# A change to a kernel

A Trainium2 kernel in Tile. Each change is traced through the code before it is run; then its result is given, and at the end why.

## The inputs

From the reference program:

~~~python
D_MODEL = 1024
BATCH = 1
SEQ = 1024
DEPTH = 1
DEC_BATCH = 8
DEC_SEQ = 1
PAST_LEN = 4096
PAGE_SIZE = 128
MIX_WIDTH = D_MODEL
MLA_HEADS = 8
MLA_HEAD_DIM = 64
ROPE_DIM = 32
KV_LORA = D_MODEL // 4
ATTN_WIDTH = MLA_HEADS * MLA_HEAD_DIM
CONV_CH = MIX_WIDTH - ATTN_WIDTH
CONV_K = 31
CONV_STATE = CONV_K - 1
MEM_TOKENS = 256
MEM_HEADS = 4
MEM_HEAD_DIM = D_MODEL // MEM_HEADS
D_FF = 4 * D_MODEL
Q_BLOCK = 128
ROPE_BASE = 10000.0
LN_EPS = 1e-5
ALPHA = (2.0 * DEPTH) ** 0.25
BETA = (8.0 * DEPTH) ** -0.25
Q_COLS = MLA_HEADS * (MLA_HEAD_DIM + ROPE_DIM)
IN_COLS = Q_COLS + KV_LORA + ROPE_DIM + 2 * CONV_CH
MLA_SCALE = (MLA_HEAD_DIM + ROPE_DIM) ** -0.5
MEM_SCALE = MEM_HEAD_DIM ** -0.5
kernel_name = 'hymba_mla_conformer_deepnorm_decoder_step'
_first_inputs = setup_inputs
_narrow_inputs = setup_inputs
~~~

The reference program's inputs, by name, type and shape:

~~~text
x_prompt: float32 [1, 1024, 1024]
x_sample: float32 [8, 1, 1024]
cache_ckv: float32 [1, 320, 128, 256]
cache_krope: float32 [1, 320, 128, 32]
state_conv: float32 [1, 8, 30, 512]
cache_mem_k: float32 [1, 8, 256, 4, 256]
cache_mem_v: float32 [1, 8, 256, 4, 256]
page_table: int32 [8, 32]
mem_prompt: float32 [1, 256, 1024]
w_in: float32 [1, 1024, 2080]
kv_norm_g: float32 [1, 256]
w_uk: float32 [1, 256, 8, 64]
w_uv: float32 [1, 256, 8, 64]
conv_w: float32 [1, 31, 512]
conv_b: float32 [1, 512]
conv_ln_g: float32 [1, 512]
conv_ln_b: float32 [1, 512]
w_o: float32 [1, 1024, 1024]
ln1_g: float32 [1, 1024]
ln1_b: float32 [1, 1024]
w_xq: float32 [1, 1024, 1024]
w_xk: float32 [1, 1024, 1024]
w_xv: float32 [1, 1024, 1024]
w_xo: float32 [1, 1024, 1024]
ln2_g: float32 [1, 1024]
ln2_b: float32 [1, 1024]
w_up: float32 [1, 1024, 4096]
w_down: float32 [1, 4096, 1024]
ln3_g: float32 [1, 1024]
ln3_b: float32 [1, 1024]
~~~

## The kernel

This version passes the check below. Parts that the changes do not touch are left out, as marked.

~~~python
from contextlib import ExitStack
import numpy as np
import concourse.bass as bass
import concourse.tile as tile
from concourse import bass_isa, mybir
from concourse._compat import with_exitstack
F32 = mybir.dt.float32
F32R = mybir.dt.float32r
BF16 = mybir.dt.bfloat16
I32 = mybir.dt.int32
AF = mybir.ActivationFunctionType
ALU = mybir.AluOpType
# ... lines 13 to 15 left out
P = 128
D = 1024
KD = D // P
S = 1024
NTL = S // P
DB = 8
NT = S + DB
CH = NT // 3
H = 8
HD = 64
RD = 32
QD = HD + RD
LAT = 256
CC = 512
NCT = CC // P
# ... lines 31 to 33 left out
MHD = 256
FF = 4096
NF = FF // P
# ... lines 37 to 51 left out
HT = NT // 2
TCH = ((0, 252), (252, HT))
NPAIR = NF // 2
KG = 2
NBLOCK = 2
# ... lines 57 to 96 left out
def decoder_step(ctx: ExitStack, tc: tile.TileContext, I: dict, O: dict):
    nc = tc.nc
    V, A, G, T = nc.vector, nc.scalar, nc.gpsimd, nc.tensor
    def pool(name, bufs=1, side="left", space=None):
# ... lines 101 to 105 left out
    class Banks:
# ... lines 107 to 109 left out
        def tile(self, shape, dtype, tag, name):
            b = self.of[tag].pop(0)
            self.of[tag].append(b)
            bank_order.remove(b)
            bank_order.append(b)
            return bank_pool.tile(shape, dtype, tag=f"bank{b}", bufs=1, name=name)
    def ff(ap):
        return ap.bitcast(F32)
    def cast(eng, dst, src):
        if eng == "a":
            return A.copy(dst, src)
        if eng == "v":
            return V.tensor_copy(dst, src)
        return G.tensor_scalar(dst, src, 1.0, 1.0, op0=ALU.mult, op1=ALU.mult)
    def lows(eng, dst, src, hi):
        return (V if eng == "v" else G).tensor_tensor(dst, src, ff(hi), op=ALU.subtract)
# ... lines 126 to 131 left out
    SP = 32
    def sample_rows(pool_, XH, XL):
        xs = pool_.tile([P, KD, SP + DB], F32R, name="xs")
        G.memset(ff(xs), 0.0)
        V.tensor_copy(xs[:, :, 0:DB], XH[:, :, S:NT])
        V.tensor_copy(xs[:, :, SP:], XL[:, :, S:NT])
        return xs
    def mm2(out, l, rh, rl, start, stop):
        T.matmul(out[:SP + DB], l, rh, start=start, stop=False)
        T.matmul(out[:SP + DB], l, rl, start=False, stop=stop)
    kp = ctx.enter_context(pool("const"))
    ident = kp.tile([P, P], F32, name="ident")
    nc.sync.dma_start(ident, I["k_ident"])
# ... lines 145 to 168 left out
    with ExitStack() as c1:
# ... lines 170 to 175 left out
        def to_T(src, rows, dh, dl, c0, he="a", le="v"):
# ... lines 177 to 189 left out
        utail, usn = mix[:CONV_S, 2, :CC], mix[SP:SP + DB, 2, :CC]
        wp = c1.enter_context(pool("w1", side="right"))
        WCOL = LAT + RD
        def load_w(cols, apart=False):
            parts, c = [], 0
            for a, n in cols:
                parts.append((c, a, n))
                c += n
            raws, hs_, ls_ = [], [], []
            for g in range(2):
                raws.append(wp.tile([P, 4, WCOL], F32, tag="raw", bufs=2, name="wraw"))
                hs_.append(wp.tile([P, 4, WCOL], F32R, tag="wh", bufs=4, name="wh"))
                ls_.append(wp.tile([P, 4, WCOL], F32R, tag="wl", bufs=4, name="wl"))
            for ps_ in [[p] for p in reversed(parts)] if apart else [parts]:
                for g in range(2):
                    for c, a, n in ps_:
                        nc.sync.dma_start(
                            raws[g][:, :, c:c + n],
                            I["w_in"][0, g * 512:(g + 1) * 512, a:a + n].rearrange("(k p) c -> p k c", p=P))
# ... lines 209 to 214 left out
        def load_x(tiles):
            for i in tiles:
                rows = P if i < NTL else DB
                xin = p0.tile([P, D], F32, tag="xin", bufs=4, name="xin")
                src = I["x_prompt"][0, i * P:(i + 1) * P, :] if i < NTL else I["x_sample"].rearrange("b t d -> (b t) d")
                nc.sync.dma_start(xin[:rows], src)
                to_T(xin, rows, XH, XL, i * P)
        def small_loads():
            for n, nm in enumerate(("conv_b", "conv_ln_g", "conv_ln_b")):
                nc.sync.dma_start(cvec[:, n, :], I[nm].rearrange("o (c p) -> p (o c)", p=P))
            nc.sync.dma_start(rope.rearrange("p a b c -> p (a b c)"), I["k_rope"])
            nc.sync.dma_start(kvg, I["kv_norm_g"].rearrange("o c -> (o c)").partition_broadcast(P))
            poff = p0.tile([P, 5], F32, name="poff")
            nc.sync.dma_start(poff, I["k_poff"])
            pexp = p0.tile([NPG, P], F32, name="pexp")
            nc.sync.dma_start(pexp, I["k_pexp"])
            pti = p0.tile([NPG, DB], I32, name="pti")
            nc.sync.dma_start(pti, I["page_table"].rearrange("b g -> g b"))
# ... lines 233 to 239 left out
            nc.sync.dma_start(cwn, I["conv_w"].rearrange("o k c -> (o k) c"))
# ... lines 241 to 244 left out
            stn = I["state_conv"].rearrange("o b k c -> (o b k) c")
# ... lines 246 to 262 left out
        for ct in range(NCT):
            wh, wl = w_next if ct == 0 else glu_w(ct)
            u = up.tile([P, CK - 1 + NT], F32, tag="u", bufs=4, name="u")
            us_.append(u)
            V.memset(u[:, 0:CK - 1], 0.0)
            for c in range(3):
# ... lines 269 to 273 left out
                for dst, w0 in ((pb, P), (pa, 0)):
                    for k in range(KD):
                        mm3(dst, wh(k, slice(w0, w0 + P)), wl(k, slice(w0, w0 + P)), XH[:, k, cols], XL[:, k, cols],
                            k == 0, k == KD - 1)
                sg = wp.tile([P, CH], F32, tag="tmp", bufs=2, name="sg")
# ... lines 279 to 291 left out
        nc.sync.dma_start(O["new_conv_s"][0, :, 0:CK - 2, :], I["state_conv"][0, :, 1:CK - 1, :])
# ... lines 293 to 306 left out
        xs = sample_rows(wp, XH, XL)
        wh, wl = load_w([(C0, LAT + RD)])
        for i in range(NTL + 1):
            rows, c0 = (P, i * P) if i < NTL else (DB, S)
            dst = cn[:, i, :] if i < NTL else cs
# ... lines 312 to 318 left out
            if i == NTL:
                ts = wp.tile([P, WCOL], F32, tag="tmp", bufs=2, name="ts")
                A.copy(ts[:DB], t[SP:SP + DB])
                V.tensor_tensor(ts[:DB], t[:DB], ts[:DB], op=ALU.add)
                t = ts
            sq = wp.tile([P, LAT], F32, tag="tmp", bufs=2, name="sq")
            ss = wp.tile([P, 1], F32, tag="ss", bufs=2, name="ss")
            A.activation(sq[:rows], t[:rows, 0:LAT], AF.Square, accum_out=ss[:rows])
            r = rstd_of(wp, ss[:rows], rows, 1.0 / LAT, "rs")
            A.copy(dst[:rows, LAT:], t[:rows, LAT:])
            V.scalar_tensor_tensor(dst[:rows, 0:LAT], t[:rows, 0:LAT], r[:rows], kvg[:rows], op0=ALU.mult, op1=ALU.mult)
            tmp = wp.tile([P, 1, RD], F32, tag="rt", bufs=2, name="rt")
            rotate(G, dst[:rows, None, LAT:], 1, tmp[:rows], rows, i)
            if i < NTL:
                nc.sync.dma_start(O["new_ckv_p"][0, 0, c0:c0 + P, :], dst[:, 0:LAT])
                nc.sync.dma_start(O["new_krope_p"][0, 0, c0:c0 + P, :], dst[:, LAT:])
            else:
                nc.sync.dma_start(O["new_ckv_s"][0, :, 0, :], dst[:, 0:LAT])
                nc.sync.dma_start(O["new_krope_s"][0, :, 0, :], dst[:, LAT:])
        for un in range(3):
            wh, wl = load_w([(un * 256, 256)])
            for i in range(NTL + 1):
                rows, c0 = (P, i * P) if i < NTL else (DB, S)
                dst = qn[:, i, :] if i < NTL else qs
# ... lines 343 to 350 left out
                A.copy(dst[:rows, cols], t[:rows] if i < NTL else t[SP:SP + DB])
                if i == NTL:
                    V.tensor_tensor(dst[:, cols], t[:DB], dst[:, cols], op=ALU.add)
                if un == 2:
                    tmp = wp.tile([P, H, RD], F32, tag="tmp", bufs=2, name="rtq")
                    rotate(V, dst[:rows].rearrange("p (h c) -> p h c", c=QD)[:, :, HD:], H, tmp[:rows], rows, i)
        for ct, u in enumerate(us_):
            cut = (512, 512, 256, 256)[ct]
            if cut:
                acc = mixC[:, ct, 0:cut]
                G.tensor_scalar(acc, u[:, 0:cut], convw[:, ct, 0:1], cvec[:, 0, ct:ct + 1], op0=ALU.mult, op1=ALU.add)
                for j in range(1, CK):
                    w = wp.tile([P, S // 2], F32, tag="tap", bufs=2, name="tap")
# ... lines 364 to 374 left out
        rows, c0 = (P, i * P) if i < NTL else (DB, S)
# ... lines 376 to 394 left out
    with ExitStack() as c3:
# ... lines 396 to 398 left out
        nc.sync.dma_start(mf, I["k_mask"])
        def lat_weights(nm):
            raw = ap_.tile([P, 2, H * HD], F32, tag="pr", bufs=5, name=nm + "raw")
            nc.sync.dma_start(raw, I[nm].rearrange("o (k p) h d -> p (o k) (h d)", p=P))
            wh = ap_.tile([P, 2, H * HD], F32R, name=nm + "h")
            wl = ap_.tile([P, 2, H * HD], F32R, name=nm + "l")
            split(wh, wl, raw, "p", "v")
# ... lines 406 to 430 left out
        def values(h4):
            v = ap_.tile([P, NTL, 4, 2, HD], F32R, tag="vhl", bufs=1, name="vhl")
            hc = slice(h4 * 4 * HD, (h4 + 1) * 4 * HD)
            for i in range(NTL):
                t = ps.tile([P, 4, HD], F32, tag="pv", name="tv")
                tf = t.rearrange("p a b -> p (a b)")
                for k in range(2):
                    ic = slice(i * P, (i + 1) * P)
                    mm3(tf, LH[:, k, ic], LL[:, k, ic], uvh[:, k, hc], uvl[:, k, hc], k == 0, k == 1)
                split(v[:, i, :, 0, :], v[:, i, :, 1, :], t)
            vhl[h4] = v
        def keys(h):
            for g in range(2):
                t = ps.tile([P, 512], F32, tag="pv", name="tk")
                cols = slice(g * 512, (g + 1) * 512)
                hc = slice(h * HD, (h + 2) * HD)
                for k in range(2):
                    mm3(t, ukh[:, k, hc], ukl[:, k, hc], LH[:, k, cols], LL[:, k, cols], k == 0, k == 1)
# ... lines 449 to 464 left out
        def scores(h, i):
# ... lines 466 to 473 left out
            for b in range(nbk):
# ... lines 475 to 482 left out
                scs.append((sc, n))
# ... lines 484 to 495 left out
        def weights(h, i):
# ... lines 497 to 520 left out
            if i % 4 == 3:
                o = os_.pop((h, g))
                dst = mixA[(h % 2) * HD:(h % 2 + 1) * HD, h // 2, g * 512:(g + 1) * 512]
                mla_end.append(A.copy(dst, o[HD:]))
                V.tensor_tensor(dst, o[:HD], dst, op=ALU.add)
# ... lines 526 to 554 left out
    with ExitStack() as c2:
# ... lines 556 to 562 left out
        ckv = I["cache_ckv"].rearrange("o n (s t) l -> (o n s) (t l)", t=8)
        krc = I["cache_krope"].rearrange("o n (s t) r -> (o n s) (t r)", t=32)
# ... lines 565 to 568 left out
        def gather_part(b, c):
            raw = (dp if b % 2 else ra).tile([P, 8, LAT], F32, tag="raw", bufs=4 + (b % 2 == 0), name="craw")
            G.indirect_dma_start(raw.rearrange("p t l -> p (t l)"), None, ckv,
                                 bass.IndirectOffsetOnAxis(ap=idx[:, b, c:c + 1], axis=0))
            raws.setdefault(b, []).append(raw)
# ... lines 574 to 577 left out
        nc.sync.dma_start(uk, I["w_uk"].rearrange("o (k p) h d -> p (o k) (h d)", p=P))
# ... lines 579 to 607 left out
        nc.sync.dma_start(summ, I["k_summ"])
# ... lines 609 to 723 left out
                on = dp.tile([P, 2, H], F32, tag="on", bufs=2, name="on")
# ... lines 725 to 730 left out
        def memory_in():
            for m in range(2):
                for g in range(2):
                    xin = pm.tile([P, 512], F32, tag="kwl", bufs=3, name="min")
                    nc.sync.dma_start(xin, I["mem_prompt"][0, m * P:(m + 1) * P, g * 512:(g + 1) * 512])
# ... lines 736 to 739 left out
        def memory_kv(h, wname, oname):
            acc = ps.tile([P, 2, MHD], F32, tag="mk", name="mk")
            for q in range(4):
                raw = pm.tile([P, 2, MHD], F32, tag="kwl", bufs=3, name="kraw")
                wh = pm.tile([P, 2, MHD], F32R, tag="kwh", bufs=2, name="kwh")
                nc.sync.dma_start(raw, I[wname][0, q * 256:(q + 1) * 256, h * MHD:(h + 1) * MHD]
                                  .rearrange("(k p) c -> p k c", p=P))
                wl = pm.tile([P, 2, MHD], F32R, tag="kwl", bufs=3, name="kwl")
                split(wh, wl, raw, "p", "v")
# ... lines 749 to 771 left out
        with tc.manual_schedule(engines={mybir.EngineType.PE}):
            for n in range(len(halves) + 3):
# ... lines 774 to 783 left out
                if n >= 3:
                    v = values(*halves[n - 3])
                    if next(v, ends) is not ends:
                        ends.append(v)
                if 1 <= n <= len(halves) and halves[n - 1][1]:
                    soft.append(softmax(halves[n - 1][0]))
# ... lines 790 to 800 left out
    spill = ctx.enter_context(tc.tile_pool(name="spill", bufs=1, space=DRAM))
    X1 = spill.tile([NT, D], F32, name="X1")
    X2 = spill.tile([NT, D], F32, name="X2")
# ... lines 804 to 809 left out
    def load_square(wp, nm, hp=None, **slot):
        out, last = [], {}
        whs = hp.tile([P, KD, D], F32R, name=f"{nm}h", **slot) if hp else None
        for k in range(KD):
            raw = wp.tile([P, D], F32, tag=f"l{k + 1}", name=f"{nm}r{k}")
            nc.sync.dma_start(raw, I[nm][0, k * P:(k + 1) * P, :])
            wh = whs[:, k] if hp else wp.tile([P, D], F32R, name=f"{nm}h{k}")
            wl = wp.tile([P, D], F32R, tag=f"l{k}", name=f"{nm}l{k}")
            last.update(split(wh, wl, raw, "pa"[k % 2], "v"))
            out.append((wh, wl))
# ... lines 820 to 825 left out
    def load_gb(pl, n):
        gb = pl.tile([P, 2, D], F32, name=f"gb{n}")
        for j, s in enumerate("gb"):
            nc.sync.dma_start(gb[:, j, :], I[f"ln{n}_{s}"].rearrange("o c -> (o c)").partition_broadcast(P))
        return gb
    def normalise(dst, src, mv, r, gb, rows, cols=slice(0, D)):
        V.scalar_tensor_tensor(dst, src, mv[:rows, 0:1], gb[:rows, 0, cols], op0=ALU.subtract, op1=ALU.mult)
        V.scalar_tensor_tensor(dst, dst, r[:rows], gb[:rows, 1, cols], op0=ALU.mult, op1=ALU.add)
# ... lines 834 to 846 left out
    def project_norm(ps, pl, wts, last, residual, gb, keep, order, npre, first, mid):
        def product(tiles):
# ... lines 849 to 853 left out
            for i in tiles:
                x = pl.tile([P, D], F32, tag="x", bufs=3, name="x")
                nc.sync.dma_start(x[:tile_cols(i)[0]], residual(i))
                rs.append(x)
                acc.append([ps.tile([P, 512], F32, tag="mm", name="po") for _ in range(2)])
# ... lines 859 to 868 left out
            for i, x, ts in zip(tiles, rs, acc):
                rows, _ = tile_cols(i)
                for n, t in enumerate(ts):
                    cols = slice(n * 512, (n + 1) * 512)
                    V.scalar_tensor_tensor(x[:rows, cols], x[:rows, cols], ALPHA, t[:rows], op0=ALU.mult, op1=ALU.add)
                    if i == NTL:
                        V.tensor_tensor(x[:rows, cols], x[:rows, cols], t[SP:SP + DB], op=ALU.add)
# ... lines 876 to 891 left out
    def x_in(i):
        return I["x_prompt"][0, i * P:(i + 1) * P, :] if i < NTL else I["x_sample"].rearrange("b t d -> (b t) d")
    with ExitStack() as c4:
        ps = Banks(mm=6, tr=2)
        wp = c4.enter_context(pool("wo", side="left"))
# ... lines 897 to 899 left out
        def sample_mix():
            uv = pl.tile([P, 2, H * HD], F32, tag="x", bufs=3, name="uvn")
            nc.sync.dma_start(uv, I["w_uv"].rearrange("o (k p) h d -> p (o k) (h d)", p=P))
# ... lines 903 to 914 left out
        with tc.issue_after(tail["pa"].ins), tc.issue_after(tail["pv"].ins):
            for i in range(3):
                split_mix(i)
            wts, last = load_square(wp, "w_o")
# ... lines 919 to 924 left out
        def load_xq(h):
            xp = xqs[h % 2]
            wh, wl = xp.tile([P, KD, 256], F32R, tag="wh", name="xwh"), []
            for g in range(2):
                ks = slice(NCT * g, NCT * g + NCT)
                raw = (xqs[1] if h else wp).tile([P, NCT, 256], F32, tag="raw" if h else "l8", name="xwr")
                nc.sync.dma_start(raw, I["w_xq"][0, g * 512:(g + 1) * 512, h * 256:(h + 1) * 256]
                                  .rearrange("(k p) c -> p k c", p=P))
                wl.append(xp.tile([P, NCT, 256], F32R, tag=f"l{g}", name="xwl"))
                split(wh[:, ks], wl[g], raw, "p", "v")
            return wh, wl
        xws = []
        project_norm(ps, pl, wts, last, x_in, gb, X1, ORD4, 3, None, lambda: (sample_mix(), xws.append(load_xq(0))))
# ... lines 938 to 967 left out
    with ExitStack() as c5:
        ps = Banks(mm=4, sq=1, qb=2, tr=1)
        ks = c5.enter_context(pool("ks", side="right"))
        xqs.append(c5.enter_context(pool("wxq2", side="right")))
        q2ab = mp.tile([P, 4, 2, NT], F32R, tag="m", name="q2ab")
        def sample_scores(h):
# ... lines 974 to 978 left out
            for g in range(4):
                kt = ks.tile([P, 2, 2, MHD], F32, tag="kt", bufs=3, name="kt")
                for j in range(2):
                    nc.sync.dma_start(kt[:, j], I["cache_mem_k"][0, 2 * g + j, :, h, :].rearrange("(m p) d -> p m d", p=P))
# ... lines 983 to 992 left out
        for h in range(MH):
            qh, qlo = (q2ab[:, 2 * h + j] if h < 2 else qx.tile([P, 2, NT], F32R, name=f"q2{j}{h}") for j in range(2))
            Q2.append((qh, qlo))
# ... lines 996 to 1013 left out
    with ExitStack() as c6:
# ... lines 1015 to 1043 left out
        def sample_values(b):
            if b == 0:
                acc.extend(ps.tile([64, 512], F32, tag="oa", name="oa") for _ in range(2))
            for m in range(2):
                w = pz[:, b, m].rearrange("p a h b -> p (a h b)")
                for n in range(2):
                    vr = pl.tile([P, 512], F32, tag="vsr", bufs=3, name="vsr")
                    nc.sync.dma_start(vr, I["cache_mem_v"][0, b, m * P:(m + 1) * P, 2 * n:2 * n + 2].rearrange("p h d -> p (h d)"))
                    vh = pl.tile([P, 512], F32R, tag="vsh", bufs=3, name="vsh")
                    vl = pl.tile([P, 512], F32R, tag="vsl", bufs=3, name="vsl")
                    split(vh, vl, vr, "p", "v")
                    T.matmul(acc[n], w, vh, start=(b == 0 and m == 0), stop=False)
                    T.matmul(acc[n], w, vl, start=False, stop=(b == DB - 1 and m == 1))
        for h in range(MH):
            kh, kl, vh, vl = kv
            qh, qlo = Q2[h]
            for g in range(2):
                pth = pl.tile([P, 2, 512], F32R, tag="pxh", bufs=2, name="pxh")
                ptl = pl.tile([P, 2, 512], F32R, tag="pxl", bufs=2, name="pxl")
                for ii in range(2):
                    sc = ps.tile([P, 2, MT], F32, tag="sc", name="scx")
                    for j in range(2):
                        i = 4 * g + 2 * ii + j
                        for e in range(2):
                            ic = slice(i * P, (i + 1) * P)
                            mm3(sc[:, j, :], qh[:, e, ic], qlo[:, e, ic], kh[:, e, :], kl[:, e, :], e == 0, e == 1)
                    nm = pl.tile([P, 2], F32, tag="nm", bufs=4, name="nmx")
                    V.reduce_max(nm, sc, axis=AX.X, negate=True)
                    pr = pl.tile([P, 2, MT], F32, tag="prx", bufs=3, name="prx")
                    sm = pl.tile([P, 2], F32, tag="smx", bufs=4, name="smx")
                    for j in range(2):
                        A.activation(pr[:, j, :], sc[:, j, :], AF.Exp, bias=nm[:, j:j + 1], scale=1.0, accum_out=sm[:, j:j + 1])
                    V.reciprocal(sm, sm)
                    for j in range(2):
                        G.tensor_scalar(pr[:, j, :], pr[:, j, :], sm[:, j:j + 1], 1.0, op0=ALU.mult, op1=ALU.mult)
                    t = ps.tile([P, 2, 2, P], F32, tag="tr", name="tpx")
                    for m in range(2):
                        for j in range(2):
                            T.transpose(t[:, m, j, :], pr[:, j, m * P:(m + 1) * P], ident)
                    tv = t.rearrange("p m j c -> p m (j c)")
                    cols = slice(ii * 256, (ii + 1) * 256)
                    split(pth[:, :, cols], ptl[:, :, cols], tv)
                for e in range(2):
                    o = ps.tile([P, 512], F32, tag="ov", name="ov")
                    for m in range(2):
                        ec = slice(e * P, (e + 1) * P)
                        mm3(o, vh[:, m, ec], vl[:, m, ec], pth[:, m, :], ptl[:, m, :], m == 0, m == 1)
                    split(XH[:, 2 * h + e, g * 512:(g + 1) * 512], XL[:, 2 * h + e, g * 512:(g + 1) * 512], o)
                if g == 0 and h + 1 < MH:
                    kv = load_kv(h + 1)
                if 2 * h + g == 1:
                    sample_softmax()
                elif 2 * h + g > 1:
                    sample_values(vb.pop(0))
        for b in vb:
            sample_values(b)
        oba = kp.tile([64, 768], F32, tag="qs", name="oba")
        obb = kp.tile([64, 256], F32, tag="cs", name="obb")
        A.copy(oba[:, 0:512], acc[0])
        A.copy(oba[:, 512:], acc[1][:, 0:256])
        A.copy(obb, acc[1][:, 256:])
        hxp.__exit__(None, None, None)
        sxp.__exit__(None, None, None)
        qxp.__exit__(None, None, None)
    with ExitStack() as c7:
        ps = Banks(mm=6, tr=2)
        wp = c7.enter_context(pool("wxo", side="left"))
        ufp = pool("wu", side="right")
        uf = ufp.__enter__()
        uwp = pool("wus", side="right")
        us2 = uwp.__enter__()
        pl = c7.enter_context(pool("p7", side="right"))
        wts, last = load_square(wp, "w_xo", mp, tag="m")
        gb = load_gb(pl, 2)
        def x1_of(i):
            rows, c0 = tile_cols(i)
            return X1[c0:c0 + rows, :]
        def sample_out():
            t = ps.tile([P, KD, 64], F32, tag="tr", name="tos")
            for k in range(KD):
                src = oba[:, k * P:(k + 1) * P] if k < 6 else obb[:, (k - 6) * P:(k - 5) * P]
                T.transpose(t[:, k, :], src, ident[:64, :64])
            os_ = pl.tile([P, KD, DB], F32, name="os")
            ol_ = pl.tile([P, KD, DB], F32, name="ol")
            for h in range(MH):
                ks = slice(2 * h, 2 * h + 2)
                A.copy(ol_[:, ks, :], t[:, ks, 32 + h * DB:32 + (h + 1) * DB])
                V.tensor_tensor(os_[:, ks, :], t[:, ks, h * DB:(h + 1) * DB], ol_[:, ks, :], op=ALU.add)
            split(XH[:, :, S:NT], XL[:, :, S:NT], os_, "v", "v")
        uraw, usum, uw = {}, {}, {}
# ... lines 1134 to 1150 stand in the diff
                    t = uf.tile([P, 4, P], F32, tag=f"s{n}", name=f"us{n}")
                    G.tensor_tensor(t, x, y, op=op)
                    usum[p, n] = t
                if q == 6:
                    summed(1, a21, a22, ALU.add)
                    summed(2, usum[p, 1], a11, ALU.subtract)
                elif q == 7:
                    summed(3, a11, a21, ALU.subtract)
                elif q == 3:
                    summed(4, a12, usum[p, 2], ALU.subtract)
                src = {1: a11, 2: a12, 4: a22, 11: a11, 12: a12, 21: a21, 22: a22}.get(q)
                if src is None:
                    src = usum[p, {3: 4, 5: 1, 6: 2, 7: 3}[q]]
                w = us2.tile([P, 2, 4, P], F32R, tag="w", bufs=4, name="uhl")
                split(w[:, 0], w[:, 1], src)
                uw[p, q] = w[:, 0], w[:, 1]
                yield
        upw = up_weights()
        project_norm(ps, pl, wts, last, x1_of, gb, X2, ORD7, 3, sample_out, lambda: [next(upw) for _ in range(4)])
    hc = {(q, g): spill.tile([P, KG, HT], F32, name=f"hc{q}{g}") for q in range(1, 8) for g in range(NPAIR // KG)}
    p8p = pool("p8")
    wp = p8p.__enter__()
    T1H, T1L = (wp.tile([P, 4, HT], F32R, name=n) for n in ("T1H", "T1L"))
    p8tp = pool("p8t")
    wt = p8tp.__enter__()
    for q in (6, 5, 1):
        for _ in range(2):
            wt.tile([P, HT], F32, tag=f"s{q}", bufs=2, name=f"s{q}")
    p8ep = pool("p8e", side="right")
    we = p8ep.__enter__()
    TT = mp.tile([P, 4, 4, HT], F32R, tag="m", name="TT")
    T2H, T2L, T3H, T3L = (TT[:, n] for n in range(4))
    up_, lo_ = slice(0, 4), slice(4, 8)
    def differences(a, b):
        w, q = b - a, slice(a - HT, b - HT)
        def whole(n, ks, cols):
            t = we.tile([P, 4, TCH[0][1]], F32, tag=f"d{n}", name=f"d{n}")[:, :, :w]
            if cols is not None:
                V.tensor_tensor(t, ff(XH[:, ks, cols]), ff(XL[:, ks, cols]), op=ALU.add)
            return t
        x11, x12, x22 = whole(0, up_, q), whole(1, up_, slice(a, b)), whole(2, lo_, slice(a, b))
        V.tensor_tensor(x11, x12, x11, op=ALU.subtract)
        t2 = whole(3, None, None)
        V.tensor_tensor(t2, x22, x11, op=ALU.subtract)
        split(T2H[:, :, q], T2L[:, :, q], t2)
        split(T1H[:, :, q], T1L[:, :, q], x11)
        V.tensor_tensor(x12, x22, x12, op=ALU.subtract)
        split(T3H[:, :, q], T3L[:, :, q], x12)
    def last_difference(a, b):
        w, q = b - a, slice(a - HT, b - HT)
        t = we.tile([P, 4, TCH[0][1]], F32, tag="d2", name="d2")[:, :, :w]
        V.tensor_tensor(t, ff(XH[:, lo_, q]), ff(XL[:, lo_, q]), op=ALU.add)
        V.tensor_tensor(t, t, ff(T2H[:, :, q]), op=ALU.subtract)
        V.tensor_tensor(t, t, ff(T2L[:, :, q]), op=ALU.subtract)
        split(XH[:, up_, a:b], XL[:, up_, a:b], t)
    first, second = slice(0, HT), slice(HT, NT)
    moving = {1: (XH[:, up_, first], XL[:, up_, first]), 2: (XH[:, lo_, first], XL[:, lo_, first]),
              3: (XH[:, lo_, second], XL[:, lo_, second]), 4: (XH[:, up_, second], XL[:, up_, second]),
              5: (T1H, T1L), 6: (T2H, T2L), 7: (T3H, T3L)}
    ps = Banks(a=4, b=2, c=2)
    acc, part, hh = {}, {}, {}
    def each(ts):
# ... lines 1213 to 1219 stand in the diff
            V.tensor_tensor(h, x, x, op=ALU.mult)
        else:
            for t, c in each(ts):
                V.tensor_tensor(x[:, c], t, other[:, c], op=ALU.add)
            V.scalar_tensor_tensor(h, x, 0.0, x, op0=ALU.max, op1=ALU.mult)
# ... lines 1225 to 1231 stand in the diff
            out(m, t)
        if n == 11:
            out(2, hh[p, 11])
        elif n == 22:
            out(5, hh[p, 22])
            summed(1, 11, 22, ALU.add)
        elif n == 12:
            summed(3, 12, 22, ALU.subtract)
            summed(6, 11, 12, ALU.add)
        elif n == 21:
            summed(4, 21, 11, ALU.subtract)
            summed(7, 21, 22, ALU.add)
    def up(p, q):
        wh, wl = uw.pop((p, q))
        mh, ml = moving[q]
        bank = "abcacaa"[q - 1]
        if q in (1, 2, 5):
            acc[p, bank] = [ps.tile([P, 512], F32, tag=bank, name=f"u{bank}") for _ in TCH]
        ts = acc[p, bank]
        for t, (a, b) in zip(ts, TCH):
            for k in range(4):
                mm3(t[:, 0:b - a], wh[:, k, :], wl[:, k, :], mh[:, k, a:b], ml[:, k, a:b],
                    k == 0 and q in (1, 2, 5), k == 3, q in (6, 7, 3, 4))
        if q in (1, 5, 6):
            s_ = wt.tile([P, HT], F32, tag=f"s{q}", bufs=2, name=f"s{q}")
            for t, c in each(ts):
                A.copy(s_[:, c], t)
            part[p, q] = s_
        else:
            n = {2: 11, 7: 22, 3: 12, 4: 21}[q]
            square(p, n, ts, None if q == 4 else part.pop((p, {2: 1, 7: 5, 3: 6}[q])))
            outputs(p, n)
    def up_blocks(p):
        for j in range(2):
            for i in range(2):
                ts = [ps.tile([P, 512], F32, tag="bc"[i] if j else "a", name="ub") for _ in TCH]
                for t, (a, b) in zip(ts, TCH):
                    cols = slice(j * HT + a, j * HT + b)
                    for k in range(KD):
                        wh, wl = uw[p, 10 * (i + 1) + k // 4 + 1]
                        mm3(t[:, 0:b - a], wh[:, k % 4, :], wl[:, k % 4, :], XH[:, k, cols], XL[:, k, cols],
                            k == 0, k == KD - 1)
                square(p, 10 * (i + 1) + j + 1, ts)
                if j and p + 1 < NBLOCK:
# ... lines 1276 to 1282 stand in the diff
            if p == 0:
                for c0 in parts:
                    differences(*c0)
        for _ in range(3):
            next(upw)
# ... lines 1288 to 1293 stand in the diff
    p8tp.__exit__(None, None, None)
    p8p.__exit__(None, None, None)
    xtbp.__exit__(None, None, None)
    YT = mp.tile([P, KD, NT], F32, tag="m", name="YT")
    NGR = NPAIR // KG
    with ExitStack() as c9:
        sp2 = c9.enter_context(pool("st2", side="right"))
        a6p = c9.enter_context(pool("a6"))
        a6 = {}
        for nm in ("ah1", "al1", "bh1", "bl1", "br1", "br0", "bh0", "bl0", "ah0", "al0"):
            sp2.tile([P, KG, HT], F32 if nm[1] == "r" else F32R, tag=nm, name=nm[:2])
        turn = {}
# ... lines 1306 to 1313 stand in the diff
                              .rearrange("(k p) c -> p k c", p=P))
# ... lines 1315 to 1328 stand in the diff
            return hi, lo
        def squares(q, g, cols):
            w = cols[1] - cols[0]
            r = in_turn("br")[:, :, :w]
            nc.sync.dma_start(r, hc[q, g][:, :, cols[0]:cols[1]])
            hi, lo = in_turn("bh")[:, :, :w], in_turn("bl")[:, :, :w]
            split(hi, lo, r)
            return hi, lo
        GOES = {3: ((0, 1, 1), (1, 1, 1)), 5: ((0, 1, 1), (0, 0, -1)), 1: ((0, 0, 1), (1, 1, 1)), 2: ((1, 0, 1), (1, 1, -1)),
                4: ((0, 0, 1), (1, 0, 1)), 7: ((0, 0, 1),), 6: ((1, 1, 1),)}
        begun = set()
        def evict(q, m, t, a, b):
            src = t
            if len(GOES[q]) == 2 and a and q != 3:
                src = a6p.tile([P, HT // 2 + 6], F32, tag="ev", bufs=4, name="ev")[:, :b - a]
                A.copy(src, t)
            for i, j, sign in GOES[q]:
                y = YT[:, 4 * i + m, j * HT + a:j * HT + b]
                if (i, j, m, a) not in begun:
                    begun.add((i, j, m, a))
                    if q == 3 and i == 0:
                        V.tensor_copy(y, src)
                    else:
                        A.mul(y, src, float(sign))
                else:
                    V.tensor_tensor(y, y, src, op=ALU.add if sign > 0 else ALU.subtract)
        y2 = None
        def norm_of(i):
            rows, c0 = tile_cols(i)
            y = us2.tile([P, 2, 512], F32, tag="w", bufs=4, name="y")
            xr = y2.tile([P, 2, 512], F32, tag="xr", bufs=3, name="xr")
            nc.sync.dma_start(xr[:rows], X2[c0:c0 + rows, :].rearrange("r (g c) -> r g c", c=512))
            st = y2.tile([P, 8], F32, tag="st", bufs=3, name="nst")
            for g in range(2):
                t = ps.tile([P, 512], F32, tag="tr", name="ty")
                for k in range(4):
                    T.transpose(t[:rows, k * P:(k + 1) * P], YT[:, 4 * g + k, c0:c0 + rows], ident)
                V.scalar_tensor_tensor(y[:rows, g], xr[:rows, g], ALPHA, t[:rows], op0=ALU.mult, op1=ALU.add,
                                       accum_out=st[:rows, g:g + 1])
                if g == 0:
                    yield
            nm, r = st[:rows, 4:5], st[:rows, 5:6]
            V.tensor_tensor(nm, st[:rows, 0:1], st[:rows, 1:2], op=ALU.add)
            V.tensor_scalar(nm, nm, -1.0 / D, 0.0, op0=ALU.mult, op1=ALU.add)
            for g in range(2):
                A.activation(xr[:rows, g], y[:rows, g], AF.Square, bias=nm, scale=1.0, accum_out=st[:rows, 2 + g:3 + g])
            V.tensor_tensor(r, st[:rows, 2:3], st[:rows, 3:4], op=ALU.add)
            V.tensor_scalar(r, r, 1.0 / D, EPS, op0=ALU.mult, op1=ALU.add)
            G.tensor_tensor(r, r, mhalf[:rows], op=ALU.pow)
            dst = O["y_p"][0, c0:c0 + rows, :] if i < NTL else O["y_s"].rearrange("b t d -> (b t) d")
            for g in range(2):
                cols = slice(g * 512, (g + 1) * 512)
                V.scalar_tensor_tensor(xr[:rows, g], y[:rows, g], nm, gb3[:rows, 0, cols], op0=ALU.add, op1=ALU.mult)
# ... lines 1382 to 1388 stand in the diff
                    for t, a, b in ts[m]:
                        mc = slice(m * P, (m + 1) * P)
                        mm3(t[:, 0:b - a], ws[0][:, k, mc], ws[1][:, k, mc], bs[0][:, k, a:b], bs[1][:, k, a:b],
                            first_ and k == 0, last_ and k == KG - 1)
                yield m
        steps = [(q, g, None) for q in DNQ[:-1] for g in range(NGR)] + [(DNQ[-1], g, c) for c in (1, 0) for g in range(NGR)]
        ready = {}
        def prepare(n):
            if n < len(steps):
                q, g, c = steps[n]
                early = {3: g // 2 - 1 if g % 2 == 0 and g else None, 4: 3 + g if g < 5 else None}.get(q)
                ready[n] = a6.get(g) if q == 6 else weights(q, g), squares(q, g, (0, HT) if c is None else TCH[c])
                if early is not None:
# ... lines 1402 to 1415 stand in the diff
                           for a, b in (TCH if c is None else TCH[c:c + 1])] for m in range(4)]
                ws, bs = ready.pop(n)
                for m in product(ws, bs, [[x[:3] for x in r] for r in ts], g == 0, g == NGR - 1):
                    if g == NGR - 1:
                        for t, a, b, o in ts[m]:
                            evict(q, m, t[:, 0:b - a], o, o + b - a)
                if c is not None:
                    at = (1 - c) * NGR + g
                    while todo and todo[0][0] <= at:
                        for _ in todo.pop(0)[1]:
                            pass
                    if at == 2 * NGR - 2:
                        ends = [norm_of(4), norm_of(5)]
                        for x in ends:
                            next(x)
            for x in ends:
                next(x, None)
    uwp.__exit__(None, None, None)
    ufp.__exit__(None, None, None)
CONV_S = CK - 1
_INS = ["x_prompt", "x_sample", "cache_ckv", "cache_krope", "state_conv", "cache_mem_k", "cache_mem_v", "page_table",
        "mem_prompt", "w_in", "kv_norm_g", "w_uk", "w_uv", "conv_w", "conv_b", "conv_ln_g", "conv_ln_b", "w_o",
        "ln1_g", "ln1_b", "w_xq", "w_xk", "w_xv", "w_xo", "ln2_g", "ln2_b", "w_up", "w_down", "ln3_g", "ln3_b"]
_OUTS = [("y_p", (1, S, D)), ("y_s", (DB, 1, D)), ("new_ckv_p", (1, 1, S, LAT)), ("new_krope_p", (1, 1, S, RD)),
         ("new_conv_p", (1, 1, CK - 1, CC)), ("new_mem_k", (1, 1, MT, MH, MHD)), ("new_mem_v", (1, 1, MT, MH, MHD)),
         ("new_ckv_s", (1, DB, 1, LAT)), ("new_krope_s", (1, DB, 1, RD)), ("new_conv_s", (1, DB, CK - 1, CC))]
def kernel(**inputs):
    import concourse.bacc as bacc
    from concourse.bass_utils import run_bass_kernel_spmd
    nc = bacc.Bacc("TRN2", target_bir_lowering=False, num_devices=1)
    arrays, ins, outs = {}, {}, {}
    feed = {n: np.ascontiguousarray(inputs[n]) for n in _INS}
    feed.update(host_constants())
    for n, a in feed.items():
        arrays["in_" + n] = a
        ins[n] = nc.dram_tensor("in_" + n, a.shape, mybir.dt.from_np(a.dtype), kind="ExternalInput").ap()
    for n, shape in _OUTS:
        outs[n] = nc.dram_tensor("out_" + n, shape, F32, kind="ExternalOutput").ap()
    with tile.TileContext(nc, schedule_with_timeline_sim=True) as tc:
        decoder_step(tc, ins, outs)
    r = run_bass_kernel_spmd(nc, [arrays], core_ids=[0])
    return tuple(r.results[0]["out_" + n] for n, _ in _OUTS)
~~~

## The check

Each version is built for the chip and then run in the instruction-level simulator with its race detector on. The run must end, and the outputs must be finite and agree with the reference within bounds. A version can fail by a data race, a semaphore race, a deadlock, NaN or inf, wrong values, a read of memory that it has not written, or a refusal by the build. The simulator fills memory that was never written with NaN and refuses most reads of bytes that still belong to an earlier tile. Tile gives a tile its slot at its first write; tiles of one tag take their slots in the order in which the code first writes them, while other ready work may be reordered; a deadlock over slots is found when the kernel is built.

## Change 1, to the kernel above

~~~diff
--- before.py
+++ after.py
@@ -1134,17 +1134,19 @@
         n0 = NBLOCK
         usteps = [(n0, 1), (n0, 2), (n0 + 1, 1), (n0 + 1, 2)] + [(p, q) for p in (n0, n0 + 1) for q in UPQ[2:]] + \
             [(p, q) for p in range(n0 + 2, NPAIR) for q in UPQ]
-        def raw_tile(name):
-            return uf.tile([P, 2 * HT], F32, tag="raw", bufs=4, name=name)[:, :D]
+        def raw_tile(name, e):
+            return uf.tile([P, D], F32, tag=f"raw{e}", bufs=2, name=name)
+        def up_raw(p):
+            uraw[p] = []
+            for e in range(2):
+                r = raw_tile("uraw", e).rearrange("p (k c) -> p k c", c=P)
+                f = (p + e * NPAIR) * P
+                nc.sync.dma_start(r, I["w_up"][0, :, f:f + P].rearrange("(k p) c -> p k c", p=P))
+                uraw[p].append(r)
         def up_weights():
             for p, q in [(p, q) for p in range(NBLOCK) for q in (11, 12, 21, 22)] + usteps:
                 if p not in uraw:
-                    uraw[p] = []
-                    for e in range(2):
-                        r = raw_tile("uraw").rearrange("p (k c) -> p k c", c=P)
-                        f = (p + e * NPAIR) * P
-                        nc.sync.dma_start(r, I["w_up"][0, :, f:f + P].rearrange("(k p) c -> p k c", p=P))
-                        uraw[p].append(r)
+                    up_raw(p)
                 r1, r2 = uraw[p]
                 a11, a12, a21, a22 = r1[:, 0:4], r1[:, 4:8], r2[:, 0:4], r2[:, 4:8]
                 def summed(n, x, y, op):
@@ -1213,7 +1215,7 @@
         return [(t[:, 0:b - a], slice(a, b)) for t, (a, b) in zip(ts, TCH)]
     def square(p, n, ts, other=None):
         x = wp.tile([P, HT], F32, tag="x", bufs=2, name="hx")
-        h = wp.tile([P, HT], F32, tag=f"h{n}", name=f"h{n}")
+        h = wp.tile([P, HT], F32, tag=f"h{n}", bufs=1 + (n == 11), name=f"h{n}")
         if other is None:
             for t, c in each(ts):
                 A.activation(x[:, c], t, AF.Relu)
@@ -1225,7 +1227,7 @@
         hh[p, n] = h
     def outputs(p, n):
         def out(m, h):
-            nc.sync.dma_start(hc[m, p // KG][:, p % KG, :], h)
+            (nc.gpsimd if p == NPAIR - 1 else nc.sync).dma_start(hc[m, p // KG][:, p % KG, :], h)
         def summed(m, x, y, op):
             t = wp.tile([P, HT], F32, tag="hs", bufs=3, name="hs")
             V.tensor_tensor(t, hh[p, x], hh[p, y], op=op)
@@ -1276,7 +1278,7 @@
                     next(upw), next(upw)
         for n in (11, 22, 12, 21):
             outputs(p, n)
-    with tc.manual_schedule(engines={mybir.EngineType.PE}):
+    with tc.manual_schedule(engines={mybir.EngineType.PE, mybir.EngineType.SP}):
         parts = ((HT, 6 * P), (6 * P, 7 * P), (7 * P, NT))
         for p in range(NBLOCK):
             up_blocks(p)
@@ -1288,6 +1290,8 @@
         for c0 in parts:
             last_difference(*c0)
         for p, q in usteps:
+            if q == 1 and NBLOCK + 2 <= p < NPAIR - 1:
+                up_raw(p + 1)
             next(upw, None)
             up(p, q)
     p8ep.__exit__(None, None, None)
@@ -1306,8 +1310,8 @@
         def in_turn(nm):
             turn[nm] = turn.get(nm, 1) ^ 1
             return sp2.tile([P, KG, HT], F32 if nm == "br" else F32R, tag=f"{nm}{turn[nm]}", name=nm)
-        def raw_block(i, j, g, other=False):
-            t = us2.tile([P, KG * 512], F32, tag="w", bufs=4, name="ar6") if other else raw_tile("ar")
+        def raw_block(i, j, g, other=0):
+            t = us2.tile([P, KG * 512], F32, tag="w", bufs=4, name="ar6") if other == 2 else raw_tile("ar", other)
             t = t.rearrange("p (k c) -> p k c", c=512)
             r0 = j * (FF // 2) + g * KG * P
             nc.sync.dma_start(t, I["w_down"][0, r0:r0 + KG * P, i * 512:(i + 1) * 512]
@@ -1315,14 +1319,14 @@
             return t
         def weights(q, g):
             if q == 6:
-                x, y = raw_block(1, 0, g, True), raw_block(0, 0, g, True)
+                x, y = raw_block(1, 0, g, 2), raw_block(0, 0, g, 2)
                 G.tensor_tensor(x, x, y, op=ALU.subtract)
                 hi, lo = (a6p.tile([P, KG, 512], F32R, name=f"a6{s_}{g}") for s_ in "hl")
             else:
                 i, j = {3: (0, 0), 5: (0, 1), 1: (1, 1), 2: (1, 0), 4: (1, 1), 7: (0, 1)}[q]
                 x = raw_block(i, j, g)
                 if q in (5, 1, 2, 7):
-                    y = raw_block(*((0, 0) if q in (5, 1) else (1, 1)), g)
+                    y = raw_block(*((0, 0) if q in (5, 1) else (1, 1)), g, 1)
                     V.tensor_tensor(x, x, y, op=ALU.subtract if q == 7 else ALU.add)
                 hi, lo = in_turn("ah")[:, :, :512], in_turn("al")[:, :, :512]
             split(hi, lo, x)
@@ -1382,7 +1386,7 @@
             for g in range(2):
                 cols = slice(g * 512, (g + 1) * 512)
                 V.scalar_tensor_tensor(y[:rows, g], xr[:rows, g], r, gb3[:rows, 1, cols], op0=ALU.mult, op1=ALU.add)
-                nc.sync.dma_start(dst[:, cols], y[:rows, g])
+                (nc.gpsimd if i not in (4, 5) else nc.sync).dma_start(dst[:, cols], y[:rows, g])
         def product(ws, bs, ts, first_, last_):
             for m in range(4):
                 for k in range(KG):
@@ -1402,14 +1406,14 @@
                     a6[early] = weights(6, early)
         ps = Banks(acc=8)
         prepare(0)
-        with tc.manual_schedule(engines={mybir.EngineType.PE}):
+        with tc.manual_schedule(engines={mybir.EngineType.PE, mybir.EngineType.SP}):
             for n, (q, g, c) in enumerate(steps):
                 if (q, g, c) == (2, 0, None):
                     y2 = c9.enter_context(pool("y2"))
                     gb3 = load_gb(y2, 3)
                 if (q, g, c) == (DNQ[-1], 0, 1):
                     ps = Banks(acc=4, tr=4)
-                    todo = [(2 * i + 1, norm_of(i)) for i in range(4)] + [(8 + 2 * i + 1, norm_of(6 + i)) for i in range(3)]
+                    todo = [(2 * i + 1, norm_of(i)) for i in range(4)] + [(n, norm_of(i)) for n, i in ((8, 6), (10, 7), (11, 8))]
                 prepare(n + 1)
                 if g == 0:
                     ts = [[(ps.tile([P, 512], F32, tag="acc", name="pd"), *((a, b) if c is None else (0, b - a)), a)
~~~

### Trace

1. The diff, hunk by hunk.
 - `raw_tile`: tag "raw" (4 slots of 2*HT) becomes `raw0` and `raw1`, 2 slots each of D floats. `up_raw(p)` is split out of the generator.
 - `square`: tag `h11` gets 2 slots; the other h tags stay at 1.
 - `out`: the `hc` stores of p = 15 go to the gpsimd queue.
 - First manual region: SP joins PE.
 - Step loop: `up_raw(p + 1)` at q == 1 for p = 4..14.
 - `raw_block` and `weights`: `other` picks raw0, raw1 or us2 tag "w".
 - `norm_of`: y stores go to gpsimd except for tiles 4 and 5.
 - Second manual region: SP joins; `todo` moves tiles 6, 7, 8 from indices 9, 11, 13 to 8, 10, 11.

2. Shapes. NT = 1032, HT = 516, NPAIR = 16, KG = 2, NGR = 8. The old raw tile was 1032 floats cut to `[:, :D]`; the new one is 1024. `up_raw` views it as 8 x 128 and `raw_block` as KG*512 = 1024, so both fit. `other == 2` still takes `us2.tile([P, KG * 512]...)`, 4096 bytes, the size of a `uhl` tile.

3. Is each `uraw[p]` loaded once, before its read? The generator yields 4 times in `mid`, 4 times in `up_blocks(0)`, then `for _ in range(3): next(upw)`. That is 8 block weights and usteps 0 to 2, so step s generates ustep s+3. Pairs 0 to 4 find `p not in uraw` and call `up_raw` themselves. At (4,1) the loop calls `up_raw(5)` while the generator is inside p = 4; at (14,1) it calls `up_raw(15)`; p = 15 fails `p < NPAIR - 1`. The generator reaches (p+1,1) four steps later and finds it present. Nothing is loaded twice or left out.

4. Raw slots under a fixed SP order. raw0 holds two pairs. `up_raw(5)` at (4,1) takes the slot of p = 3. The last weight of p = 3 is ustep s-1, generated at step s-4, so every reader of that tile is already in the code. p = 2 and 3 take the slots of 0 and 1, whose block weights are all generated by then; p = 4 takes that of p = 2, whose last part is generated before p = 3's. The split of ustep s-1 needs a `uhl` slot: with 4 slots it takes that of ustep s-5, whose matmuls are earlier on PE. No load on SP waits for something later in SP or PE order.

5. Does SP order block on an h tile? usteps begin (2,1), (2,2), (3,1), (3,2), then the rest of p = 2. `hh[2, 11]` is read by `summed(6, 11, 12...)` and `summed(4, 21, 11...)`, both after (3,2) in the code. At (3,2), `out(2, hh[3, 11])` stands on SP ahead of the remaining p = 2 stores. With one slot, h11 of p = 3 would wait for p = 2's later sums; those use rotating `hs` slots freed by stores now behind it on SP, a possible cycle. The line `bufs=1 + (n == 11)` gives p = 3 a second slot, so that store can finish. p = 4 takes the slot of p = 2 after all p = 2 outputs. Tags h22, h12 and h21 do not interleave, as `for p in (n0, n0 + 1) for q in UPQ[2:]` runs p outermost. The suspicion is closed there.

6. The other rotating tags. Each `hs` tile is stored directly after it is made, so three slots turn over in code order. `s1` has 2 slots for the parts of p = 2 and 3. In `up_blocks(0)`, the two `next(upw)` after j = 1, i = 0 take the w slots of (0,11) and (0,12), whose last matmuls are just above; i = 1 does the same for 21 and 22.

7. The p = 15 stores on gpsimd. Source h or hs in SBUF, destination DRAM `hc[m, 7]`, both fp32: a plain copy, legal on SWDGE. The later load `nc.sync.dma_start(r, hc[q, g]...)` is on another queue. The Trainium skill's DMA page says that DMAs are ordered only by a completion semaphore. `hc` is a tile of the `spill` pool, so the write and read are tracked and the load waits for the store. h and hs slots likewise wait for the store to finish.

8. Phase 9 loads. `prepare(n+1)` comes before the product of n. in_turn tags alternate two slots, so step n+1 takes those of n-1, whose matmuls are already emitted. weights for q = 5 take x in raw0 and y in raw1; q = 3 and 4 take raw0 only. Each raw is read within its own `weights` call, so the third load waits only on earlier arithmetic. The ar6 pair takes w slots left by the last `uhl` tiles, then its own; it has its readers in the same call.

9. Do the earlier norms read finished columns? `a6` holds weights for q = 6, and its early cases fall in 3 and 4. With 6 as the last q, `GOES[6]` touches only i = 1, j = 1, columns 516 and up. DNQ itself is not printed, but norms of tiles 0..3 in the last phase already need this. c = 1 covers 768..1031 and is evicted at index 7. Tile 6 starts at column 768, tile 7 at 896, tile 8 at 1024; running them at 8, 10 and 11 follows that eviction. Tiles 4 and 5 (512..767) still start at 14 with rows k 0..3 and finish after 15. The `n` in the new list comprehension is local to it, so `prepare(n + 1)` keeps the loop's n.

10. Slots of `norm_of`. y uses w with 4 slots, in order 0, 1, 2, 3, 6, 7, 8, 4, 5. Each of the first seven runs to its store before the next begins; 4 and 5 are open together and hold two. xr has 3 slots. The gpsimd stores are not held to SP order, and the two sync stores come after every load. PSUM stays at acc=4, tr=4.

11. Space. h11 adds 2064 bytes; raw gives back 128. Phase 8, in printed tiles: XH and XL 66048 (by their indices), `m` 33024, raw 16384, s 8192, w 16384, T1 16512, x, h and hs 20800, wt 12480, d 16128, ident 512, qs 3072 and cs 1152. The sum is 210688 of about 212,800. The rest of `kp` is left out, so the total cannot be closed; about 2 KiB remains for it.

12. Weighing. The riskiest new access is the in-order SP store of `hh[3, 11]`, closed by the second h11 slot. The raw prefetch closes on step 4 and the moved norms on step 9. No cycle or untracked access shows. What is left is space in phase 8, then the unseen lines. The forecast is that the version passes.

Verdict before the run: it passes the check (chance of passing: 81 in 100).

### Result

The version passed the check. It also gave the right result on a Trainium2 chip.

## Why change 1 passed

A near version deadlocked:

~~~text
DeadlockException: Deadlock detected!
Tile h11_12605 (needed by I-12608, InstTensorScalarPtr from kernel.py::1226) is waiting for a slot of tag 'h11' (without tag= or offset=, a tile's tag is its name) of pool 'p8' (bufs=1); all of that tag's slots are held by h11_12536.
Tile hs_12786 (needed by I-12787, InstTensorTensor from kernel.py::1233) is waiting for a slot of tag 'hs' (without tag= or offset=, a tile's tag is its name) of pool 'p8' (bufs=3); all of that tag's slots are held by hs_12711, hs_12746, hs_12749.
[cut]
~~~

From that version to this one:

~~~diff
--- before.py
+++ after.py
@@ -1216,5 +1216,5 @@
     def square(p, n, ts, other=None):
         x = wp.tile([P, HT], F32, tag="x", bufs=2, name="hx")
-        h = wp.tile([P, HT], F32, tag=f"h{n}", name=f"h{n}")
+        h = wp.tile([P, HT], F32, tag=f"h{n}", bufs=1 + (n == 11), name=f"h{n}")
         if other is None:
             for t, c in each(ts):
~~~

The riskiest place is the SP queue, which the change puts under `tc.manual_schedule`, so the `hc` stores go out in code order. `usteps` runs (2, 1), (2, 2), (3, 1), (3, 2) first, so `out(2, hh[3, 11])` stands on SP ahead of the stores of pair 2's sums. Pair 2 makes five sums in `hs`, which has `bufs=3`. `summed(4, 21, 11, ...)`, a reader of `hh[2, 11]`, comes after three others as `outputs` is likely called, in the order 22, 12, 21 (`UPQ` is not printed).

With one `h11` slot this closes a ring. The new `h11` waits for the old one's last reader, that reader waits for an `hs` slot, and that slot waits for a store behind `out(2, hh[3, 11])` on SP. The near version's message shows two links: `h11_12605` waits on `h11_12536` with `bufs=1`, and `hs_12786` waits on three held `hs` tiles. The SP link is cut off, so it is likely, and it follows from the code.

The only differing line, `bufs=1 + (n == 11)`, gives pair 3 its own slot. Before the change one slot sufficed because SP was not in the manual region, so a ready store need not wait behind that one. The rule comes from the code and the message.

The trace in hindsight. The forecast was right. Step 5 decided it: it found the ring through SP and `hs` and closed it with the second `h11` slot, as the near version's run confirms. Its list of readers omits `summed(1, 11, 22, ALU.add)`, also after (3, 2), which alters nothing.

One step is false. Step 10: "the two sync stores" is wrong, since tiles 4 and 5 each store two halves, making four; they do follow every load.

Step 11's sum recounts to 210688 bytes, about 2 KiB under about 212,800, with the rest of `kp` left out; the pass settles that doubt. Step 9 rested on the unprinted `DNQ` ending in 6, and steps 3 to 5 on the unprinted `UPQ`; the pass bears both out.

To carry over. When a change fixes a DMA queue to code order, follow each store that is issued ahead of an older group's stores: its source tile must not need a slot whose last reader waits for buffers that those later stores free.
